# A change to a kernel

A Trainium2 kernel in Tile for eight cores. Each change is traced through the code before it is run; then its result is given, and at the end why.

## The inputs

From the reference program:

~~~python
D_MODEL = 1024
BATCH = 1
SEQ = 1024
DEPTH = 2
N_META = 16
BLOCK = 128
MLA_HEADS = 4
Q_LORA = 256
KV_LORA = 256
QK_NOPE = 128
QK_ROPE = 64
QK_HEAD = QK_NOPE + QK_ROPE
V_HEAD = 128
MLA_WIDTH = MLA_HEADS * V_HEAD
RET_HEADS = 4
RET_HEAD = 128
RET_WIDTH = RET_HEADS * RET_HEAD
MIX_WIDTH = MLA_WIDTH + RET_WIDTH
IN_SIZES = (Q_LORA, KV_LORA, QK_ROPE, RET_WIDTH, RET_WIDTH, RET_WIDTH, RET_WIDTH)
N_IN = sum(IN_SIZES)
D_FF = -(-(8 * D_MODEL) // (3 * 256)) * 256
ROPE_BASE = 10000.0
EPS = 1e-6
NEG_INF = -1e30
kernel_name = "hybrid_mla_retention_swiglu"
_drawn_inputs = setup_float32
def setup_float32(seed: int = 0) -> dict:
    key = jax.random.key(0)
    ks = jax.random.split(key, 20)
    def w(k, shape, fan_in):
        return jax.random.normal(k, shape, jnp.float32) * fan_in ** -0.5
    def gain(k, shape):
        return 1.0 + 0.02 * jax.random.normal(k, shape, jnp.float32)
    return {
        "x": jax.random.normal(ks[0], (BATCH, SEQ, D_MODEL), jnp.float32),
        "meta_tokens": jax.random.normal(ks[1], (N_META, D_MODEL), jnp.float32),
        "attn_norm_g": gain(ks[2], (DEPTH, D_MODEL)),
        "w_in": w(ks[3], (DEPTH, D_MODEL, N_IN), D_MODEL),
        "q_a_norm_g": gain(ks[4], (DEPTH, Q_LORA)),
        "w_q_b": w(ks[5], (DEPTH, Q_LORA, MLA_HEADS * QK_HEAD), Q_LORA),
        "kv_a_norm_g": gain(ks[6], (DEPTH, KV_LORA)),
        "w_kv_b": w(ks[7], (DEPTH, KV_LORA, MLA_HEADS * (QK_NOPE + V_HEAD)), KV_LORA),
        "q_norm_g": gain(ks[8], (DEPTH, QK_HEAD)),
        "k_norm_g": gain(ks[9], (DEPTH, QK_HEAD)),
        "mla_out_norm_g": gain(ks[10], (DEPTH, MLA_WIDTH)),
        "ret_norm_g": gain(ks[11], (DEPTH, RET_WIDTH)),
        "ret_norm_b": 0.02 * jax.random.normal(ks[12], (DEPTH, RET_WIDTH), jnp.float32),
        "w_out": w(ks[13], (DEPTH, MIX_WIDTH, D_MODEL), MIX_WIDTH),
        "ffn_norm_g": gain(ks[14], (DEPTH, D_MODEL)),
        "w_gate_up": w(ks[15], (DEPTH, D_MODEL, 2 * D_FF), D_MODEL),
        "w_down": w(ks[16], (DEPTH, D_FF, D_MODEL), D_FF),
    }
def setup_float32(seed=0):
    import zlib
    import numpy as np
    out = dict(_drawn_inputs(seed))
    spreads = {}
    factors = {'q_a_norm_g': 4.605,
     'q_norm_g': 4.995,
     'k_norm_g': 4.458,
     'mla_out_norm_g': 3.331,
     'ret_norm_g': 6.061,
     'ret_norm_b': 5.621,
     'ffn_norm_g': 3.393}
    for name, (base, spread) in spreads.items():
        noise = np.random.default_rng([zlib.crc32(name.encode()), seed]).standard_normal(out[name].shape)
        drawn = base * np.exp(spread * noise) if base else spread * noise
        out[name] = __import__('jax').numpy.asarray(drawn.astype(out[name].dtype))
    for name, factor in factors.items():
        out[name] = (out[name] * factor).astype(out[name].dtype)
    return out
def setup_inputs():
    return {k: jnp.asarray(v).astype(jnp.bfloat16) for k, v in setup_float32(0).items()}
~~~

## The kernel

This version passes the check below. Parts that the changes do not touch are left out, as marked.

~~~python
import ml_dtypes
import numpy as np
import concourse.bass as bass
import concourse.tile as tile
from concourse import mybir
F32 = mybir.dt.float32
BF = mybir.dt.bfloat16
FH = mybir.dt.float16
ACT = mybir.ActivationFunctionType
ALU = mybir.AluOpType
AX = mybir.AxisListType
ALL = ("core_a", "core_b", "hbm")
GROUPS = [list(range(8))]
T = 130
# ... lines 15 to 18 left out
def host_tables():
# ... lines 20 to 24 left out
    rope = np.zeros((8, 128, 4, T), np.float32)
    mask = np.zeros((8, 128, 1024), np.float32)
# ... lines 27 to 32 left out
    for c in range(8):
# ... lines 34 to 36 left out
        rope[c, :, 0] = np.tile(np.cos(am).T, (4, 1))
        rope[c, :, 1] = np.tile(np.sin(am).T, (4, 1))
        rope[c, :, 2] = np.tile(np.cos(ar).T, (2, 1))
        rope[c, :, 3] = np.tile(np.sin(ar).T, (2, 1))
        q = 128 * c + np.arange(128)
        mask[c] = np.where(q[:, None] >= np.arange(1024)[None], 0.0, NEG)
# ... lines 43 to 53 left out
    t["rope"] = rope.reshape(8 * 128, 4 * T)
    t["mask"] = mask.reshape(8 * 128, 1024).astype(ml_dtypes.bfloat16)
    t["percore"] = np.concatenate([coef, mmask, mdec], 2).reshape(8 * 128, 164)
    d = idx[None, :] - idx[:, None]
    dec = np.stack([np.where(d >= 0, np.exp(np.maximum(d, 0) * lg[h]), 0.0) * ks for h in range(4)], 1)
    xi = np.broadcast_to(np.stack([np.exp((idx + 1) * lg[h]) for h in range(4)])[None], (128, 4, 128))
# ... lines 60 to 66 left out
    t["cst"] = np.concatenate([a.reshape(128, -1) for a in (dec, xi, zeta, zm, reph)], 1).astype(np.float16)
    def rot(D, n):
        m = np.zeros((128, 128))
        for b in range(n):
            for i in range(D // 2):
                m[b * D + i, b * D + i + D // 2] = -1.0
                m[b * D + i + D // 2, b * D + i] = 1.0
        return m
    r64, r128 = rot(64, 2), rot(128, 1)
# ... lines 76 to 88 left out
def kernel(tc, ins, outs):
    nc = tc.nc
    V, S, G, P, SY = nc.vector, nc.scalar, nc.gpsimd, nc.tensor, nc.sync
    tabs = {k: nc.inline_tensor(np.ascontiguousarray(v), name="tab_" + k) for k, v in host_tables().items()}
    out = outs[0]
    pid = G.partition_id()
    from contextlib import ExitStack
    with ExitStack() as st:
        cp = st.enter_context(tc.sbuf_pool(name="cst", bufs=1))
        wp = st.enter_context(tc.sbuf_pool(name="wts", bufs=1))
# ... lines 99 to 109 stand in the diff
        def bc(ap, shape):
            return ap.to_broadcast(list(shape))
        st.enter_context(tc.manual_schedule(engines={mybir.EngineType.PE, mybir.EngineType.Activation, mybir.EngineType.DVE, mybir.EngineType.SP}))
        ones = cp.tile([128, 768], BF, name="ones")
        S.dma_start(out=ones[:], in_=tabs["ones"][:, :])
        xt = act("xt", [128, 1024], BF)
        SY.dma_start(out=xt[:], in_=ins["x"][0])
# ... lines 117 to 121 left out
        def warm(n):
            pw = mm([128, 512])
            for i in range(n):
                P.matmul(pw[:], dum[:, 0:128], dum[:], start=True, stop=True)
        ga1 = cp.tile([16, 128], BF, name="ga1")
        SY.dma_start(out=ga1[:], in_=ins["attn_norm_g"].rearrange("l (k p) -> (l k) p", p=128))
        mt = act("mt", [2, 1024], BF)
        S.dma_start(out=mt[:], in_=ins["meta_tokens"][:, :])
        S.preload_act_table_set("natural_log_exp_and_others")
        rope = cp.tile([128, 4, T], F32, name="rope")
        G.dma_start(out=rope[:].rearrange("p a t -> p (a t)"), in_=tabs["rope"][bass.ds(pid * 128, 128), :])
        ga2 = cp.tile([12, 256], BF, name="ga2")
        V.memset(ga2[:], 0.0)
        gb = cp.tile([40, 128], BF, name="gb")
        off = {"k_norm_g": 8, "q_norm_g": 10}
        S.dma_start(out=ga2[0:4, 0:128], in_=ins["kv_a_norm_g"].rearrange("l (k p) -> (l k) p", p=128))
        SY.dma_start(out=ga2[8:10, 0:192], in_=ins["k_norm_g"][:, :])
        mats = cp.tile([128, 640], FH, name="mats")
        S.dma_start(out=mats[:], in_=tabs["mats"][:, :])
        pc = cp.tile([128, 164], F32, name="pc")
        G.dma_start(out=pc[:], in_=tabs["percore"][bass.ds(pid * 128, 128), :])
        mask = cp.tile([128, 1024], BF, name="mask")
        G.dma_start(out=mask[:], in_=tabs["mask"][bass.ds(pid * 128, 128), :])
        S.dma_start(out=ga2[4:8, 0:128], in_=ins["q_a_norm_g"].rearrange("l (k p) -> (l k) p", p=128))
        S.dma_start(out=ga2[10:12, 0:192], in_=ins["q_norm_g"][:, :])
        cst = cp.tile([128, 1544], FH, name="cst")
        r = 0
        for n, k in (("mla_out_norm_g", 8), ("ret_norm_g", 8), ("ret_norm_b", 8), ("ffn_norm_g", 16)):
            G.dma_start(out=gb[r:r + k, :], in_=ins[n].rearrange("l (k p) -> (l k) p", p=128))
# ... lines 151 to 154 left out
        o1024, o256, o1 = [ones[:, 128 * i:128 * i + 128] for i in range(3)]
        opar = [ones[:, 384 + 128 * i:512 + 128 * i] for i in range(2)]
        identb = ones[:, 640:768]
        dec = cst[:, 0:512]
        xi = cst[:, 512:1024]
# ... lines 160 to 175 left out
        def gains(nm, g_, n, w_=1):
            gf = cp.tile([128, w_, n], F32, name=nm + "f")
            pg = mm([128, w_, n], BF)
            for i in range(w_):
                P.transpose(pg[:, i], g_[:, 128 * i:128 * i + 128], identb[0:n, 0:n])
            V.tensor_copy(out=gf[:], in_=pg[:])
            return gf[:].rearrange("p w n -> p (w n)")
        def diags(a, b):
            for i in range(a, b):
                V.tensor_scalar(diag[:, i, :], ident, pc[:, i:i + 1], None, op0=ALU.mult)
# ... lines 186 to 193 left out
        V.tensor_copy(out=h[:, 0:4, 0:128], in_=pst[0][:])
        S.copy(h[:, 4:8, 0:128], pst[1][:])
        V.tensor_copy(out=h[:, :, 128:130], in_=psm[:])
        GN = gains("ga1", ga1, 16)
        def ring(name, shape, tag="ring", bufs=7):
            return wp.tile(list(shape), BF, name=name, tag=tag, bufs=bufs)
        queue = []
        def wdma(out, in_):
            d = SY.dma_start(out=out, in_=in_)
            queue.append(d)
# ... lines 204 to 206 left out
        def wload(l):
            w = {}
            win = ins["w_in"][l].rearrange("(k p) n -> p k n", p=128)
            wa = wp.tile([128, 8, 576], BF, name="wa", tag="wa", bufs=1)
            wdma(wa[:, :, 256:576], win[:, :, 256:576])
            wkv = wp.tile([128, 2, 1024], BF, name="wkv", tag="wkv", bufs=1)
            wdma(wkv[:], ins["w_kv_b"][l].rearrange("(k p) n -> p k n", p=128))
            wdma(wa[:, :, 0:256], win[:, :, 0:256])
            wq = wp.tile([128, 2, 768], BF, name="wq", tag="wq", bufs=1)
            w["a"], w["kv"], w["q"] = wa, wkv, wq
            for i, nm in ((1, "rk"), (2, "rv"), (0, "rq"), (3, "rg")):
# ... lines 218 to 248 left out
        def powm(o, i, eps):
            S.activation(o, i, ACT.Ln, bias=epsc[:, 0:1] if eps == EPS else epsc[:, 1:2])
            S.activation(o, o, ACT.Exp, scale=-0.5)
        GRP = ((0, 3), (3, 3), (6, 2))
        class Norm:
            def __init__(self, gain, TT):
                self.gain, self.TT = gain, TT
                self.hg = act("hg", [128, 8, T], F32)
# ... lines 257 to 268 stand in the diff
            def finish(self):
                TT = self.TT
                warm(4)
                hn = act("hn", [128, 8, T], FH)
                rs = act("rs", [128, T], F32)
                powm(rs[:, 0:TT], self.ps[:, 0:TT], EPS)
                for a in range(0, 6, 2):
                    V.tensor_tensor(hn[:, a:a + 2, 0:TT], self.hg[:, a:a + 2, 0:TT],
                                    bc(rs[:, 0:TT].unsqueeze(1), [128, 2, TT]), op=ALU.mult)
                for k in (6, 7):
                    V.scalar_tensor_tensor(hn[:, k, 0:TT], h[:, k, 0:TT], self.gain[:, k:k + 1], rs[:, 0:TT], op0=ALU.mult, op1=ALU.mult)
                return hn
        def lin(ps, w, c0, n, src, t0, t1):
            for k in range(8):
                P.matmul(ps, w[:, k, c0:c0 + n], src[:, k, t0:t1], start=k == 0, stop=k == 7)
        na = Norm(GN[:, 0:8], T)
# ... lines 285 to 291 stand in the diff
        for l in range(2):
            first = l == 0
            TQ = T if first else 128
            hn = na.finish()
# ... lines 296 to 304 stand in the diff
                    for i in range(2):
                        lin(two(pb, j, TT)[:, i], w_[nm_], 256 * j + 128 * i, 128, hn, 0, TT)
            sqk = act("sqk", [128, 3, T], BF)
            sqq = act("sqq", [128, 2, T], BF)
            ckn = act("ckn", [128, 2, T], FH)
# ... lines 310 to 315 left out
            msend = act("msend", [2, 2, 512], FH)
            mvsend = act("mvsend", [2, 512], FH)
            rk_ = act("rk_", [128, 4, T], F32)
            sqn = act("sqn", [128, 4, T], BF)
            rqn = act("rqn", [128, 4, T], F32)
            sqn2 = act("sqn2", [128, 4, T], BF)
# ... lines 322 to 326 left out
            kh = act("kh", [128, 4, T], FH)
            qh = act("qh", [128, 4, T], FH)
# ... lines 329 to 331 left out
            for i in range(2):
                lin(pkv[:, i, :], w["a"], 256 + 128 * i, 128, hn, 0, T)
            lin(pkv[0:64, 2, :], w["a"], 512, 64, hn, 0, T)
            S.activation(sqk[:, 0:2, :], pkv[:, 0:2, :], ACT.Square)
            if first:
                V.tensor_copy(out=ga2[:, 192:256], in_=ga2[:, 128:192])
                GA = gains("ga2", ga2, 12, 2)
            V.tensor_scalar(kpe[:], pkv[0:64, 2, :], GA[0:64, 12 + ko + l:13 + ko + l], None, op0=ALU.mult)
            pcq = mm([128, 2, T])
            for i in range(2):
                lin(pcq[:, i, 0:TQ], w["a"], 128 * i, 128, hn, 0, TQ)
# ... lines 343 to 346 left out
            S.activation(sqk[0:64, 2, :], pkv[0:64, 2, :], ACT.Square)
            S.activation(sqq[:, :, 0:TQ], pcq[:, :, 0:TQ], ACT.Square)
            for k in range(2):
                V.scalar_tensor_tensor(ckn[:, k, :], pkv[:, k, :], GA[:, 2 * l + k:2 * l + k + 1], rkv[:], op0=ALU.mult, op1=ALU.mult)
            prd = mm([128, 2, T])
            P.matmul(prd[:, 0, :], dupT[0:64, :], kpe[:], start=True, stop=True)
            P.matmul(prd[:, 1, :], rdupT[0:64, :], kpe[:], start=True, stop=True)
# ... lines 354 to 360 stand in the diff
                linear(w, "rk", T, (0,), prk)
            pss2 = mm([128, T])
            for k in range(2):
                P.matmul(pss2[:, 0:TQ], o256, sqq[:, k, 0:TQ], start=k == 0, stop=k == 1)
            powm(rq_[:, 0:TQ], pss2[:, 0:TQ], EPS)
# ... lines 366 to 371 stand in the diff
                    hh = 2 * j + i
                    for k in range(2):
                        P.matmul(two(pk, j, T)[:, i], w["kv"][:, k, hh * 256:hh * 256 + 128], ckn[:, k, :], start=k == 0, stop=k == 1)
                S.activation(sqn[:, 2 * j:2 * j + 2, :], two(pk, j, T), ACT.Square)
            wv = w["kv"][:, :, :].rearrange("p k (h c) -> p k h c", h=4)
# ... lines 377 to 379 left out
            for j in range(2):
                psk = mm([128, 2, T])
                for i in range(2):
                    P.matmul(psk[:, i, :], o1, sqn[:, 2 * j + i, :], start=True, stop=False)
                    P.matmul(psk[:, i, :], o1[0:64, :], sqk[0:64, 2, :], start=False, stop=True)
                powm(rk_[:, 2 * j:2 * j + 2, :], psk[:], 192 * EPS)
                V.scalar_tensor_tensor(ksend[:, j, 0:2, :], two(pk, j, T), GA[:, ko + l:ko + l + 1],
                                       rk_[:, 2 * j:2 * j + 2, :], op0=ALU.mult, op1=ALU.mult)
                for p_ in range(2):
                    sl = slice(64 * p_, 64 * p_ + 64)
                    V.tensor_tensor(ksend[sl, j, 2, :], krr[sl, :], rk_[sl, 2 * j + p_, :], op=ALU.mult)
            S.copy(vsend[:], pv[:])
# ... lines 392 to 394 left out
            S.copy(mvsend[:], pvm[:])
            with tc.collective(replica_groups=GROUPS, shared_outs=[KT[:], VA[:], mallv[:]], sems=4, stream="kv") as cc:
                inc = []
                for j in range(2):
                    inc.append(cc.remote_dma_broadcast_einops(KT[:, j].rearrange("p r a t -> p r (a t)"),
# ... lines 400 to 402 left out
                inc.append(cc.remote_dma_broadcast_einops(VA[:], vsend[:], remote_sem=cc.sems[2], repeat="R p f -> S p R f"))
# ... lines 404 to 411 left out
            S.activation(sqr[:, :, 0:TQ], pqr[:, :, 0:TQ], ACT.Square)
            pq = big([128, 2, 512])
            for j in range(2):
                for i in range(2):
                    hh = 2 * j + i
# ... lines 417 to 423 stand in the diff
                pr = mm([128, 2, T])
                for i in range(2):
                    P.matmul(pr[:, i, 0:TT], r128T, src[:, 2 * j + i, 0:TT], start=True, stop=True)
                return pr
            def rope_out(o, ps, pr, j, TT, eng):
                t1 = act("t1", [128, 2, T], F32, bufs=2)
                t2 = act("t2", [128, 2, T], F32, bufs=2)
# ... lines 431 to 437 stand in the diff
            for j in range(2):
                psq = mm([128, 2, T])
                for i in range(2):
                    P.matmul(psq[:, i, 0:TQ], o1, sqn2[:, 2 * j + i, 0:TQ], start=True, stop=False)
                    P.matmul(psq[:, i, 0:TQ], opar[i], sqr[:, j, 0:TQ], start=False, stop=True)
                powm(rqn[:, 2 * j:2 * j + 2, 0:TQ], psq[:, :, 0:TQ], 192 * EPS)
            linear(w, "rv", T, (0,), prv)
            S.copy(rv16[:, 0:2, :], two(prv, 0, T))
            for j in range(2):
                V.scalar_tensor_tensor(qn[:, 2 * j:2 * j + 2, 0:TQ], two(pq, j, TQ), GA[:, qo + l:qo + l + 1],
                                       rqn[:, 2 * j:2 * j + 2, 0:TQ], op0=ALU.mult, op1=ALU.mult)
            for p_ in range(2):
                sl = slice(64 * p_, 64 * p_ + 64)
                V.scalar_tensor_tensor(qr16[sl, :, 0:TQ], pqr[sl, :, 0:TQ], GA[sl, 12 + qo + l:13 + qo + l], rqn[sl, p_::2, 0:TQ],
# ... lines 452 to 457 stand in the diff
            for i in range(4):
                P.transpose(pkt[:, i, :], kh[:, i, 0:128], ident)
            if first:
                V.tensor_copy(out=zeta[:], in_=cst[:, 1024:1032])
            V.tensor_tensor(kz[:], pkt[:], bc(zeta[:, 0:4].unsqueeze(2), [128, 4, 128]), op=ALU.mult)
            pv2 = mm([128, 4, 128], FH)
            for i in range(4):
                P.transpose(pv2[:, i, :], rv16[:, i, 0:128], ident)
            S.copy(rv[:], pv2[:])
            pm = mm([2, 8, 128], FH)
# ... lines 468 to 481 stand in the diff
                i2 = cc.remote_dma_broadcast_einops(UA[:], usend[:], remote_sem=cc.sems[1], repeat="R p f -> S p R f")
# ... lines 483 to 488 stand in the diff
            t1 = act("t1", [128, 2, T], F32, bufs=2)
            t2 = act("t2", [128, 2, T], F32, bufs=2)
            V.tensor_tensor(t1[:, :, 0:TQ], qr16[:, :, 0:TQ], bc(rope[:, 0:1, 0:TQ], [128, 2, TQ]), op=ALU.mult)
            V.tensor_tensor(t2[:, :, 0:TQ], prt[:, :, 0:TQ], bc(rope[:, 1:2, 0:TQ], [128, 2, TQ]), op=ALU.mult)
# ... lines 493 to 533 stand in the diff
            smm = act("smm", [128, 4, 16], F32)
            nb = act("nb", [128, 4], F32)
            ssum = act("ssum", [128, 8], F32)
            oss = act("oss", [128, 8], F32)
            y = act("y", [128, 8, T], FH)
            hd = {}
            def metascores():
# ... lines 541 to 544 left out
                V.tensor_reduce(mx[:], psm_[:], axis=AX.X, op=ALU.max)
                S.copy(smm[:], psm_[:])
            def scores(hh):
                pS = big([128, 1024])
                for a in range(2):
# ... lines 550 to 559 stand in the diff
                S.activation(pmz2[:, hh % 2, 0:16], smm[:, hh, :], ACT.Exp, bias=nb[:, hh:hh + 1], scale=sc, accum_out=ssum[:, 4 + hh:5 + hh])
                s_ = ssum[:, hh:hh + 1]
                hd["P", hh] = pr_
            def turn(hh):
                pT = mm([128, 8, 128], FH)
                for i in range(8):
                    P.transpose(pT[:, i, :], hd["P", hh][:, 128 * i:128 * i + 128], ident)
                P.transpose(hd["X"][:, hh, :], pmz2[:, hh % 2, :], ident)
                pt = act("pt", [128, 8, 128], FH, bufs=2)
                V.tensor_copy(out=pt[:], in_=pT[:])
                ptm = act("ptm", [128, 128], FH, bufs=2)
                V.tensor_copy(out=ptm[:], in_=hd["X"][:, hh, :])
                hd["T", hh] = (pt, ptm)
            def values(hh):
                pt, ptm = hd["T", hh]
                po = hd["O"][:, hh, :]
                P.matmul(po, ptm[:], mallv[:, 128 * hh:128 * hh + 128], start=True, stop=False)
                for i in range(8):
                    P.matmul(po, pt[:, i, :], VA[:, i, 128 * hh:128 * hh + 128], start=False, stop=i == 7)
            def rms_rows(po_, l2, ss, nm):
                junk = act("osq", [128, 128], BF)
                S.activation(junk[:], po_, ACT.Square, scale=128.0 ** -0.5, accum_out=ss)
                S.activation(ss, ss, ACT.Ln, bias=l2)
                S.activation(ss, ss, ACT.Exp, scale=-0.5)
                o = act(nm, [128, 128], FH, bufs=2)
                V.tensor_scalar(o[:], po_, ss, None, op0=ALU.mult)
                return o
            def onorm(hh):
                s_ = ssum[:, hh:hh + 1]
                V.tensor_tensor(s_, s_, ssum[:, 4 + hh:5 + hh], op=ALU.add)
                V.tensor_scalar(oss[:, 4 + hh:5 + hh], s_, s_, EPS, op0=ALU.mult, op1=ALU.mult)
                hd["N", hh] = rms_rows(hd["O"][:, hh, :], oss[:, 4 + hh:5 + hh], oss[:, hh:hh + 1], "on")
            def yout(hh):
                P.transpose(hd["X"][:, 4 + hh, :], hd["N", hh][:], ident)
                S.activation(y[:, hh, 0:128], hd["X"][:, 4 + hh, :], ACT.Copy, scale=GB[:, mo + hh:mo + hh + 1])
            def stack(src, nm):
                ps = mm([128, 128])
                for hh in range(4):
                    P.matmul(ps[:], reph[:, 128 * hh:128 * hh + 128], src[:, 128 * hh:128 * hh + 128], start=hh == 0, stop=hh == 3)
                b = act(nm, [128, 128], FH)
                V.tensor_copy(out=b[:], in_=ps[:])
                return b
            def gnorm(po_, nh, nm):
# ... lines 603 to 609 left out
                V.scalar_tensor_tensor(mv[:, 0:nh, 0], mv[:, 0:nh, 0], -1.0, mv[:, 0:nh, 1], op0=ALU.mult, op1=ALU.mult)
                o = act(nm, [128, 4, 128], FH)
                for i in range(nh):
                    S.activation(o[:, i, :], po_[:, i, :], ACT.Identity, scale=mv[:, i, 1:2], bias=mv[:, i, 0:1])
                return o
            def metastate():
                kmz = act("kmz", [128, 4, 128], FH)
                for i in range(4):
                    V.tensor_scalar(kmz[:, i, :], mall[:, 0, 128 * i:128 * i + 128], zeta[:, 4 + i:5 + i], None, op0=ALU.mult)
                pu0 = mm([128, 4, 128])
                for i in range(4):
                    P.matmul(pu0[:, i, :], kmz[:, i, :], mall[:, 1, 128 * i:128 * i + 128], start=True, stop=True)
                u0 = act("u0", [128, 4, 128], FH)
                S.copy(u0[:], pu0[:])
                return u0
            def state(u0):
                pst_ = mm([128, 4, 128])
                for i in range(4):
                    P.matmul(pst_[:, i, :], diag[:, i, :], u0[:, i, :], start=True, stop=False)
                    for c in range(8):
                        P.matmul(pst_[:, i, :], diag[:, 4 * c + 4 + i, :], UA[:, c, 128 * i:128 * i + 128], start=False, stop=c == 7)
                sst = act("sst", [128, 4, 128], FH)
                S.copy(sst[:], pst_[:])
                return sst
# ... lines 634 to 639 left out
            def yret(orn):
# ... lines 641 to 644 left out
                V.tensor_tensor(tt[:], prT[:], sg[:, :, 0:128], op=ALU.mult)
                V.tensor_tensor(y[:, 4:8, 0:128], tt[:], sgb[:, :, 0:128], op=ALU.add)
            def mq_scores():
                for i, src in enumerate((qn, qrz, qh)):
                    G.tensor_copy(out=qmz[:, i, :, 0:2], in_=src[:, :, 128:130])
                qm = [qmz[:, i].rearrange("p h i -> p (h i)") for i in range(3)]
                pm_ = mm([128, 4, 16])
                for hh in range(4):
                    P.matmul(pm_[:, hh, :], qm[0], KT[:, hh // 2, :, hh % 2, 128:130], start=True, stop=False)
                    P.matmul(pm_[:, hh, :], qm[1], KT[:, hh // 2, :, 2, 128:130], start=False, stop=True)
                smq = act("smq", [128, 64], F32)
                mq = act("mq", [128, 2], F32)
                V.tensor_tensor(smq[:], pm_[:].rearrange("p h k -> p (h k)"), mmask, op=ALU.add)
                V.tensor_reduce(mq[:, 0:1], smq[:], axis=AX.X, op=ALU.max)
                V.tensor_scalar(mq[:, 1:2], mq[:, 0:1], -sc, None, op0=ALU.mult)
                sume = act("sume", [128, 3], F32)
                S.activation(sz[:, 0, 0:64], smq[:], ACT.Exp, bias=mq[:, 1:2], scale=sc, accum_out=sume[:, 0:1])
                V.tensor_scalar(sume[:, 1:2], sume[:, 0:1], sume[:, 0:1], EPS, op0=ALU.mult, op1=ALU.mult)
                hd["vst"] = stack(mallv, "vst")
                return qm, sume
            def mq_ret(qm):
                pkm = mm([128, 4, 128], FH)
                for i in range(4):
                    P.transpose(pkm[:, i, :], mall[:, 0, 128 * i:128 * i + 128], ident)
                kmT = act("kmT", [128, 4, 16], FH)
                V.tensor_copy(out=kmT[:], in_=pkm[:, :, 0:16])
                hd["rst"] = stack(mall[:, 1], "rst")
                prm = mm([128, 64])
                P.matmul(prm[:], qm[2], kmT[:].rearrange("p h k -> p (h k)"), start=True, stop=True)
                V.tensor_tensor(sz[:, 1, 0:64], prm[:], mdec, op=ALU.mult)
            def mq_out():
                pzt = mm([128, 2, 128], FH)
                for i in range(2):
                    P.transpose(pzt[:, i, :], sz[:, i, :], ident)
                szt = act("szt", [128, 2, 128], FH)
                V.tensor_copy(out=szt[:], in_=pzt[:])
                pom = mm([128, 2, 128])
                P.matmul(pom[:, 0, :], szt[:, 0, :], hd["vst"][:], start=True, stop=True)
                P.matmul(pom[:, 1, :], szt[:, 1, :], hd["rst"][:], start=True, stop=True)
                return pom
            def mq_norm(pom, sume):
                onm = rms_rows(pom[:, 0, :], sume[:, 1:2], sume[:, 2:3], "onm")
                orm = gnorm(pom[:, 1:2, :], 1, "orm")
                return onm, orm
            def mq_y(onm, orm):
                pmT = mm([128, 2, 128], FH)
                P.transpose(pmT[:, 0, :], onm[:], ident)
                P.transpose(pmT[:, 1, :], orm[:, 0, :], ident)
                v0 = pmT[:, 0, :].rearrange("p (h i) -> p h i", h=4)
                v1 = pmT[:, 1, :].rearrange("p (h i) -> p h i", h=4)
                V.tensor_tensor(y[:, 0:4, 128:130], v0[:, :, 0:2], bc(GB[:, mo:mo + 4].unsqueeze(2), [128, 4, 2]), op=ALU.mult)
                tm = act("tm", [128, 4, 2], F32)
                V.tensor_tensor(tm[:], v1[:, :, 0:2], sg[:, :, 128:130], op=ALU.mult)
# ... lines 698 to 746 stand in the diff
                    for k in ks:
# ... lines 748 to 766 stand in the diff
                pg = mm([128, 2, T])
                pu_ = mm([128, 2, T])
                for j in range(2):
                    lin(pg[:, j, 0:TQ], w["g%d" % i], 128 * j, 128, hf, 0, TQ)
                for j in range(2):
                    lin(pu_[:, j, 0:TQ], w["g%d" % i], 256 + 128 * j, 128, hf, 0, TQ)
                th = act("th", [128, 2, T], F32, bufs=2)
                last_tanh = S.activation(th[:, :, 0:TQ], pg[:, :, 0:TQ], ACT.Tanh, scale=0.5)
                tg = act("tg", [128, 2, T], F32, bufs=2)
                V.scalar_tensor_tensor(tg[:, :, 0:TQ], th[:, :, 0:TQ], 1.0, pg[:, :, 0:TQ], op0=ALU.add, op1=ALU.mult)
                V.tensor_tensor(aa[:, 2 * i:2 * i + 2, 0:TQ], pu_[:, :, 0:TQ], tg[:, :, 0:TQ], op=ALU.mult)
            if first:
                pre = S.preload_act_table_set("natural_log_exp_and_others")
                tc.add_manual_dep(pre.ins, last_tanh.ins.name, mybir.DependencyInfo(mybir.DependencyClass.NoSync, mybir.DependencyReason.DATA),
                                  reason="table order")
                w2 = wload(1)
                na = Norm(GN[:, 8:16], T)
                pg3 = acc3()
                def down(g, ks):
                    o0, n = GRP[g]
                    for k in ks:
# ... lines 788 to 796 stand in the diff
                    down(g, range(16, 22))
                    V.scalar_tensor_tensor(h[:, o0:o0 + n, :], pg3[g][:, 0:n, :], 0.5, h[:, o0:o0 + n, :], op0=ALU.mult, op1=ALU.add)
# ... lines 799 to 804 stand in the diff
        hT = act("hT", [128, 1024], F32)
        for a in range(2):
            pf = mm([128, 4, 128])
# ... lines 808 to 815 stand in the diff
            for k in ks:
                P.matmul(pd[q], aa[:, k, 0:128], w["d%d" % (k // 4)][:, k % 4, 256 * q:256 * q + 256], start=k == 0, stop=k == 21)
        for k in range(16):
            for q in range(4):
                down2(q, range(k, k + 1))
        for q in range(4):
            down2(q, range(16, 22))
            V.scalar_tensor_tensor(om[:, q, :], pd[q], 0.5, hT[:, 256 * q:256 * q + 256], op0=ALU.mult, op1=ALU.add)
        evs = [ev[q // 2][:, q % 2] for q in range(4)]
        with tc.collective(replica_groups=GROUPS, shared_outs=evs, sems=4, stream="o") as cc:
            inc = [cc.remote_dma_broadcast_einops(evs[q], om[:, q, :], remote_sem=cc.sems[q], repeat="R p f -> S p R f") for q in range(4)]
# ... lines 827 to 830 left out
~~~

## The check

Each version is built for the chip and then run in the instruction-level simulator with its race detector on. The run must end, and the outputs must be finite and agree with the reference within bounds. A version can fail by a data race, a semaphore race, a deadlock, NaN or inf, wrong values, a read of memory that it has not written, or a refusal by the build. The simulator fills memory that was never written with NaN and refuses most reads of bytes that still belong to an earlier tile. Tile gives a tile its slot at its first write; tiles of one tag take their slots in the order in which the code first writes them, while other ready work may be reordered; a deadlock over slots is found when the kernel is built. The race detector takes semaphore waits and drains, with what follows from them, as order. Queue order serves between TensorE's matmuls and transposes, except in the row-tile case below; on another engine it does not order a compute instruction's write after an earlier compute instruction's read, whatever the distance. It also counts as data races, when nothing orders them, two engines on one PSUM bank and 32-partition quadrant, reads included; two matmuls from different row tiles of one tiling mode into one bank and quadrant; and two Pool instructions in which different Q7 cores both read or both write the same 16 partitions, the cores being counted from each operand's start partition. A wait on an engine's compute instruction covers its earlier compute instructions. Most reads of SBUF or PSUM bytes last written under another tensor's name are refused, padding included.

## Change 1, to the kernel above

~~~diff
--- before.py
+++ after.py
@@ -99,11 +99,12 @@
         ap_ = st.enter_context(tc.sbuf_pool(name="act", bufs=1))
         pp = st.enter_context(tc.psum_pool(name="ps", bufs=1))
         def mm(shape=(128, 512), dt=F32, n=None):
-            return pp.tile(list(shape), dt, name="mm", tag="mm", bufs=4)
+            return pp.tile(list(shape), dt, name="mm", tag="mm", bufs=6)
         def big(shape, dt=F32):
-            return pp.tile(list(shape), dt, name="big", tag="big", bufs=2)
+            return pp.tile(list(shape), dt, name="big", tag="big", bufs=1)
         SH = {"kh16": ("x16", 2), "rv16": ("x16", 2), "qh16": ("x16", 2), "rk_": ("rn", 1), "rqn": ("rn", 1), "sqn": ("sqn", 1),
-              "sqn2": ("sqn", 1), "xt": ("b2k", 2), "mt": ("b2k", 2), "sq": ("b2k", 2), "om": ("b2k", 2), "hT": ("hg", 1), "identf": ("on", 2)}
+              "sqn2": ("sqn", 1), "xt": ("b2k", 2), "mt": ("b2k", 2), "sq": ("b2k", 2), "om": ("b2k", 2), "hT": ("hg", 1), "identf": ("on", 2),
+              "sS0": ("aa", 1), "sS1": ("hg", 1)}
         def act(name, shape, dt, bufs=1):
             tag, bufs = SH.get(name, (name, bufs))
             return ap_.tile(list(shape), dt, name=name, tag=tag, bufs=bufs)
@@ -257,12 +258,12 @@
                 self.sq = act("sq", [128, 8, T], BF)
                 self.ps = None
             def feed(self, a, n):
-                TT = self.TT
-                S.activation(self.sq[:, a:a + n, 0:TT], h[:, a:a + n, 0:TT], ACT.Square)
+                S.activation(self.sq[:, a:a + n, 0:self.TT], h[:, a:a + n, 0:self.TT], ACT.Square)
+            def sums(self, a, n):
                 if self.ps is None:
                     self.ps = mm([128, T])
                 for k in range(a, a + n):
-                    P.matmul(self.ps[:, 0:TT], o1024, self.sq[:, k, 0:TT], start=k == 0, stop=k == 7)
+                    P.matmul(self.ps[:, 0:self.TT], o1024, self.sq[:, k, 0:self.TT], start=k == 0, stop=k == 7)
             def scale(self, a, n, eng):
                 eng.tensor_tensor(self.hg[:, a:a + n, 0:self.TT], h[:, a:a + n, 0:self.TT],
                                 bc(self.gain[:, a:a + n].unsqueeze(2), [128, n, self.TT]), op=ALU.mult)
@@ -285,7 +286,8 @@
         w = wload(0)
         na.feed(0, 4)
         na.feed(4, 4)
-        warm(3)
+        na.sums(0, 4)
+        na.sums(4, 4)
         na.scale(0, 3, V)
         na.scale(3, 3, V)
         S.dma_start(out=cst[:], in_=tabs["cst"][:, :])
@@ -296,9 +298,18 @@
             KT = wp.tile([128, 2, 8, 3, T], FH, name="KT", tag="kt", bufs=1)
             VA = wp.tile([128, 8, 512], FH, name="VA", tag="vu", bufs=2)
             UA = wp.tile([128, 8, 512], FH, name="UA", tag="vu", bufs=2)
+            if first:
+                dg = iter(range(0, 36, 4))
+            def diag_step():
+                if first:
+                    i = next(dg, None)
+                    if i is not None:
+                        diags(i, i + 4)
             ko, qo = off["k_norm_g"], off["q_norm_g"]
             go, bo = off["ret_norm_g"] + 4 * l, off["ret_norm_b"] + 4 * l
             def two(t, j, TT):
+                if isinstance(t, list):
+                    return t[j][:, :, 0:TT]
                 return t[:, j, 0:2 * T].rearrange("p (a t) -> p a t", a=2)[:, :, 0:TT]
             def linear(w_, nm_, TT, js, pb):
                 for j in js:
@@ -354,7 +365,8 @@
             for i in range(2):
                 V.tensor_tensor(kr[:, i, :], prd[:, i, :], rope[:, i, :], op=ALU.mult)
             V.tensor_tensor(krr[:], kr[:, 0, :], kr[:, 1, :], op=ALU.add)
-            prk = big([128, 2, 512])
+            diag_step()
+            prk = [mm([128, 2, T])]
             if first:
                 warm(2)
             else:
@@ -366,6 +378,7 @@
             for k in range(2):
                 V.scalar_tensor_tensor(cqn[:, k, 0:TQ], pcq[:, k, 0:TQ], GA[:, 4 + 2 * l + k:5 + 2 * l + k], rq_[:, 0:TQ],
                                        op0=ALU.mult, op1=ALU.mult)
+            diag_step()
             pk = big([128, 2, 512])
             for j in range(2):
                 for i in range(2):
@@ -417,7 +430,10 @@
                     for k in range(2):
                         P.matmul(two(pq, j, TQ)[:, i], w["q"][:, k, hh * 128:hh * 128 + 128], cqn[:, k, 0:TQ], start=k == 0, stop=k == 1)
                 S.activation(sqn2[:, 2 * j:2 * j + 2, 0:TQ], two(pq, j, TQ), ACT.Square)
+            prk.append(mm([128, 2, T]))
             linear(w, "rk", T, (0, 1) if first else (1,), prk)
+            diag_step()
+            diag_step()
             for j in range(2):
                 S.copy(kh16[:, 2 * j:2 * j + 2, :], two(prk, j, T))
             def rot(src, j, TT):
@@ -431,7 +447,7 @@
                 V.tensor_tensor(t1[:, :, 0:TT], ps, bc(rope[:, 2:3, 0:TT], [128, 2, TT]), op=ALU.mult)
                 V.tensor_tensor(t2[:, :, 0:TT], pr[:, :, 0:TT], bc(rope[:, 3:4, 0:TT], [128, 2, TT]), op=ALU.mult)
                 eng.tensor_tensor(o[:, 2 * j:2 * j + 2, 0:TT], t1[:, :, 0:TT], t2[:, :, 0:TT], op=ALU.add)
-            prv = big([128, 2, 512])
+            prv = [mm([128, 2, T]), mm([128, 2, T])]
             for j in range(2):
                 pr = rot(kh16, j, T)
                 rope_out(kh, two(prk, j, T), pr, j, T, V)
@@ -452,6 +468,8 @@
                                        op0=ALU.mult, op1=ALU.mult)
             linear(w, "rv", T, (1,), prv)
             S.copy(rv16[:, 2:4, :], two(prv, 1, T))
+            diag_step()
+            diag_step()
             kz = act("kz", [128, 4, 128], FH)
             rv = act("rv", [128, 4, 128], FH)
             pkt = mm([128, 4, 128], FH)
@@ -468,14 +486,12 @@
             for i in range(4):
                 P.transpose(pm[:, i, :], kh[:, i, 128:130], ident)
                 P.transpose(pm[:, 4 + i, :], rv16[:, i, 128:130], ident)
-            S.copy(msend[:].rearrange("p a f -> p (a f)"), pm[:].rearrange("p a f -> p (a f)"))
-            prq = big([128, 2, 512])
-            linear(w, "rq", TQ, (0,), prq)
             pu = mm([128, 4, 128])
             for i in range(4):
                 P.matmul(pu[:, i, :], kz[:, i, :], rv[:, i, :], start=True, stop=True)
             usend = act("usend", [128, 512], FH)
             S.copy(usend[:], pu[:].rearrange("p a f -> p (a f)"))
+            S.copy(msend[:].rearrange("p a f -> p (a f)"), pm[:].rearrange("p a f -> p (a f)"))
             with tc.collective(replica_groups=GROUPS, shared_outs=[mall[:], UA[:]], sems=2, stream="u") as cc:
                 i1 = cc.remote_dma_broadcast_einops(mall[0:16].rearrange("p a f -> p (a f)"), msend[:].rearrange("p a f -> p (a f)"),
                                                     remote_sem=cc.sems[0], repeat="R p f -> S (R p) f")
@@ -483,6 +499,7 @@
                 cc.wait_inc(cc.sems[0], i1, acquire=[mall[:]])
                 cc.wait_inc(cc.sems[1], i2, acquire=[UA[:]])
             fload(l, w)
+            diag_step()
             prt = mm([128, 2, T])
             for j in range(2):
                 P.matmul(prt[:, j, 0:TQ], r64T, qr16[:, j, 0:TQ], start=True, stop=True)
@@ -493,41 +510,47 @@
             for p_ in range(2):
                 sl = slice(64 * p_, 64 * p_ + 64)
                 V.tensor_tensor(qrz[sl, p_::2, 0:TQ], t1[sl, :, 0:TQ], t2[sl, :, 0:TQ], op=ALU.add)
-            linear(w, "rq", TQ, (1,), prq)
+            diag_step()
+            if first:
+                GB = gains("gb", gb, 40)
             qh16 = act("qh16", [128, 4, T], FH)
-            for j in range(2):
-                S.copy(qh16[:, 2 * j:2 * j + 2, 0:TQ], two(prq, j, TQ))
-            prg = big([128, 2, 512])
-            linear(w, "rg", TQ, (0,), prg)
-            for j in range(2):
-                pr = rot(qh16, j, TQ)
-                rope_out(qh, two(prq, j, TQ), pr, j, TQ, V)
             qx = act("qx", [128, 4, 128], FH)
-            G.tensor_tensor(qx[:], qh[:, :, 0:128], xi.rearrange("p (h t) -> p h t", h=4), op=ALU.mult)
-            linear(w, "rg", TQ, (1,), prg)
             sg = act("sg", [128, 4, T], F32)
             sgb = act("sgb", [128, 4, T], F32)
-            for j in range(2):
-                V.tensor_scalar(sg[:, 2 * j:2 * j + 2, 0:TQ], two(prg, j, TQ), -40.0, None, op0=ALU.max)
-            if first:
-                GB = gains("gb", gb, 40)
-                diags(0, 36)
-            def silu_gate():
-                for j in range(2):
-                    th = act("th", [128, 2, T], F32, bufs=2)
-                    sj = sg[:, 2 * j:2 * j + 2, 0:TQ]
-                    S.activation(th[:, :, 0:TQ], sj, ACT.Exp, scale=-1.0)
-                    S.activation(th[:, :, 0:TQ], th[:, :, 0:TQ], ACT.Ln, bias=1.0)
-                    S.activation(th[:, :, 0:TQ], th[:, :, 0:TQ], ACT.Exp, scale=-1.0)
-                    G.tensor_tensor(sj, th[:, :, 0:TQ], sj, op=ALU.mult)
-                G.tensor_tensor(sgb[:, :, 0:TQ], sg[:, :, 0:TQ], bc(GB[:, bo:bo + 4].unsqueeze(2), [128, 4, TQ]), op=ALU.mult)
-                G.tensor_tensor(sg[:, :, 0:TQ], sg[:, :, 0:TQ], bc(GB[:, go:go + 4].unsqueeze(2), [128, 4, TQ]), op=ALU.mult)
-            silu_gate()
-            psr = mm([128, 4, 128])
-            for i in range(4):
-                P.matmul(psr[:, i, :], kh[:, i, 0:128], qh[:, i, 0:128], start=True, stop=True)
             srt = act("srt", [128, 4, 128], FH)
-            V.tensor_tensor(srt[:], psr[:], dec.rearrange("p (h t) -> p h t", h=4), op=ALU.mult)
+            def rq_lin(j):
+                ps = mm([128, 2, T])
+                for i in range(2):
+                    lin(ps[:, i, 0:TQ], w["rq"], 256 * j + 128 * i, 128, hn, 0, TQ)
+                S.copy(qh16[:, 2 * j:2 * j + 2, 0:TQ], ps[:, :, 0:TQ])
+            def rq_rot(j):
+                pr = rot(qh16, j, TQ)
+                t1 = act("t1", [128, 2, T], F32, bufs=2)
+                t2 = act("t2", [128, 2, T], F32, bufs=2)
+                V.tensor_tensor(t1[:, :, 0:TQ], qh16[:, 2 * j:2 * j + 2, 0:TQ], bc(rope[:, 2:3, 0:TQ], [128, 2, TQ]), op=ALU.mult)
+                V.tensor_tensor(t2[:, :, 0:TQ], pr[:, :, 0:TQ], bc(rope[:, 3:4, 0:TQ], [128, 2, TQ]), op=ALU.mult)
+                V.tensor_tensor(qh[:, 2 * j:2 * j + 2, 0:TQ], t1[:, :, 0:TQ], t2[:, :, 0:TQ], op=ALU.add)
+                G.tensor_tensor(qx[:, 2 * j:2 * j + 2], qh[:, 2 * j:2 * j + 2, 0:128], xi.rearrange("p (h t) -> p h t", h=4)[:, 2 * j:2 * j + 2],
+                                op=ALU.mult)
+            def rg_lin(j):
+                ps = mm([128, 2, T])
+                for i in range(2):
+                    lin(ps[:, i, 0:TQ], w["rg"], 256 * j + 128 * i, 128, hn, 0, TQ)
+                V.tensor_scalar(sg[:, 2 * j:2 * j + 2, 0:TQ], ps[:, :, 0:TQ], -40.0, None, op0=ALU.max)
+            def silu_gate(j):
+                th = act("th", [128, 2, T], F32, bufs=2)
+                sj = sg[:, 2 * j:2 * j + 2, 0:TQ]
+                S.activation(th[:, :, 0:TQ], sj, ACT.Exp, scale=-1.0)
+                S.activation(th[:, :, 0:TQ], th[:, :, 0:TQ], ACT.Ln, bias=1.0)
+                S.activation(th[:, :, 0:TQ], th[:, :, 0:TQ], ACT.Exp, scale=-1.0)
+                G.tensor_tensor(sj, th[:, :, 0:TQ], sj, op=ALU.mult)
+                G.tensor_tensor(sgb[:, 2 * j:2 * j + 2, 0:TQ], sj, bc(GB[:, bo + 2 * j:bo + 2 * j + 2].unsqueeze(2), [128, 2, TQ]), op=ALU.mult)
+                G.tensor_tensor(sj, sj, bc(GB[:, go + 2 * j:go + 2 * j + 2].unsqueeze(2), [128, 2, TQ]), op=ALU.mult)
+            def inner():
+                psr = mm([128, 4, 128])
+                for i in range(4):
+                    P.matmul(psr[:, i, :], kh[:, i, 0:128], qh[:, i, 0:128], start=True, stop=True)
+                V.tensor_tensor(srt[:], psr[:], dec.rearrange("p (h t) -> p h t", h=4), op=ALU.mult)
             sc = float(192.0 ** 0.5)
             mo = off["mla_out_norm_g"] + 4 * l
             mx = act("mx", [128, 4], F32)
@@ -550,10 +573,11 @@
                     P.matmul(pS[:, 512 * a:512 * a + 512], qn[:, hh, 0:128], KT[:, hh // 2, 4 * a:4 * a + 4, hh % 2, 0:128], start=True, stop=False)
                     P.matmul(pS[:, 512 * a:512 * a + 512], qrz[:, hh, 0:128], KT[:, hh // 2, 4 * a:4 * a + 4, 2, 0:128], start=False, stop=True)
                 mh = act("mh", [128, 1], F32, bufs=2)
-                V.tensor_tensor_reduce(out=pS[:], in0=pS[:], in1=mask[:], scale=1.0, scalar=mx[:, hh:hh + 1], op0=ALU.add, op1=ALU.max,
+                sS = act("sS%d" % (hh % 2), [128, 1024], F32)
+                V.tensor_tensor_reduce(out=sS[:], in0=pS[:], in1=mask[:], scale=1.0, scalar=mx[:, hh:hh + 1], op0=ALU.add, op1=ALU.max,
                                        accum_out=mh[:])
                 V.tensor_scalar(nb[:, hh:hh + 1], mh[:], -sc, None, op0=ALU.mult)
-                hd["S", hh] = pS
+                hd["S", hh] = sS
             def probs(hh):
                 pr_ = act("pr_", [128, 1024], FH, bufs=2)
                 S.activation(pr_[:], hd["S", hh][:], ACT.Exp, bias=nb[:, hh:hh + 1], scale=sc, accum_out=ssum[:, hh:hh + 1])
@@ -698,49 +722,58 @@
                 V.tensor_tensor(y[:, 4:8, 128:130], tm[:], sgb[:, :, 128:130], op=ALU.add)
             metascores()
             scores(0)
+            rq_lin(0)
+            rq_lin(1)
+            rq_rot(0)
+            rq_rot(1)
+            probs(0)
             scores(1)
-            probs(0)
-            if first:
-                qm, sume = mq_scores()
+            diag_step()
             hd["X"] = mm([128, 8, 128], FH)
             hd["O"] = mm([128, 4, 128])
             turn(0)
+            rg_lin(0)
             probs(1)
             scores(2)
             values(0)
+            onorm(0)
+            silu_gate(0)
             turn(1)
-            onorm(0)
+            rg_lin(1)
+            inner()
             probs(2)
             scores(3)
-            u0 = metastate()
             values(1)
             yout(0)
-            if first:
-                mq_ret(qm)
+            onorm(1)
+            silu_gate(1)
+            if first:
+                qm, sume = mq_scores()
             turn(2)
-            onorm(1)
             probs(3)
-            sst = state(u0)
+            u0 = metastate()
             values(2)
             yout(1)
+            onorm(2)
+            if first:
+                mq_ret(qm)
+            sst = state(u0)
+            turn(3)
+            values(3)
+            if first:
+                pom = mq_out()
             orn = cross(sst)
-            turn(3)
-            onorm(2)
-            values(3)
             yout(2)
+            onorm(3)
+            if first:
+                onm, orm = mq_norm(pom, sume)
             yret(orn)
             if first:
-                pom = mq_out()
-                onorm(3)
-                onm, orm = mq_norm(pom, sume)
-            else:
-                onorm(3)
+                mq_y(onm, orm)
             def acc3():
-                pa, pb = big([128, 2, 512]), big([128, 2, 512])
-                return [(pa[:, 0], pa[:, 1], pb[:, 0])[g][:, 0:3 * T].rearrange("p (a t) -> p a t", a=3) for g in range(3)]
+                return [mm([128, 3, T]) for g in range(3)]
             nf = Norm(GB[:, off["ffn_norm_g"] + 8 * l:off["ffn_norm_g"] + 8 * l + 8], TQ)
             pg3 = acc3()
-            order = (4, 5, 6, 7, 0, 1, 2, 3)
             def wout(ks, gs=(0, 1, 2)):
                 for g in gs:
                     o0, n = GRP[g]
@@ -748,19 +781,21 @@
                         for i in range(n):
                             oc = o0 + i
                             wt = w["o0"][:, k - 4] if k >= 4 else w["o1"][:, k]
-                            P.matmul(pg3[g][:, i, 0:TQ], wt[:, 128 * oc:128 * oc + 128], y[:, k, 0:TQ], start=k == 4 and i == 0, stop=k == 3 and i == n - 1)
-            if first:
-                mq_y(onm, orm)
-            wout(order[0:4])
-            wout(order[4:7])
+                            P.matmul(pg3[g][:, i, 0:TQ], wt[:, 128 * oc:128 * oc + 128], y[:, k, 0:TQ], start=k == 4 and i == 0,
+                                     stop=k == 3 and i == n - 1)
+            wout((4, 5, 6, 7))
+            wout((0, 1, 2))
+            yout(3)
             warm(2)
-            yout(3)
             for g, (o0, n) in enumerate(GRP):
-                wout(order[7:8], (g,))
+                wout((3,), (g,))
                 V.tensor_tensor(h[:, o0:o0 + n, 0:TQ], h[:, o0:o0 + n, 0:TQ], pg3[g][:, 0:n, 0:TQ], op=ALU.add)
                 nf.feed(o0, n)
                 if g < 2:
                     nf.scale(o0, n, (G, V)[g])
+            warm(3)
+            for o0, n in GRP:
+                nf.sums(o0, n)
             hf = nf.finish()
             aa = act("aa", [128, 22, T], BF)
             for i in range(11):
@@ -788,9 +823,7 @@
                         for i in range(n):
                             P.matmul(pg3[g][:, i, :], w["d%d" % (k // 4)][:, k % 4, 128 * (o0 + i):128 * (o0 + i) + 128], aa[:, k, :],
                                      start=k == 0 and i == 0, stop=k == 21 and i == n - 1)
-                for g in range(3):
-                    down(g, range(1))
-                for k in range(1, 16):
+                for k in range(16):
                     for g in range(3):
                         down(g, range(k, k + 1))
                 for g, (o0, n) in enumerate(GRP):
@@ -799,6 +832,10 @@
                     na.feed(o0, n)
                     if g < 2:
                         na.scale(o0, n, (G, V)[g])
+                    if g:
+                        na.sums(*GRP[g - 1])
+                warm(3)
+                na.sums(*GRP[2])
                 w = w2
         identf = act("identf", [128, 128], F32)
         V.tensor_copy(out=identf[:], in_=identb)
@@ -808,8 +845,7 @@
             for k in range(4):
                 P.transpose(pf[:, k, :], h[:, 4 * a + k, 0:128], identf[:])
             S.copy(hT[:, 512 * a:512 * a + 512], pf[:].rearrange("p a f -> p (a f)"))
-        pds = [big([128, 2, 512]), big([128, 2, 512])]
-        pd = [pds[q // 2][:, q % 2, 0:256] for q in range(4)]
+        pd = [mm([128, 256])[:] for q in range(4)]
         ev = [wp.tile([128, 2, 8, 256], BF, name="ev0", tag="wa", bufs=1), wp.tile([128, 2, 8, 256], BF, name="ev1", tag="vu", bufs=2)]
         om = act("om", [128, 4, 256], BF)
         def down2(q, ks):
~~~

### Trace

1. Hunks in order.
   - Tag `mm` goes from 4 to 6 one-bank slots, and `big` from 2 to 1 two-bank slot. `sS0` joins tag `aa`, and `sS1` joins `hg`.
   - `Norm.feed` loses its matmuls to a new `sums`, and the start calls `na.sums` twice instead of `warm(3)`.
   - `diag_step` spreads `diags(0, 36)`.
   - `two` accepts a list, and `prk` and `prv` become lists of `mm` tiles.
   - The `msend` copy moves after `usend`, and `GB` is built earlier.
   - The rq, rg, silu and inner parts become functions called between attention heads.
   - `scores` writes its masked result to SBUF `sS`. The head schedule is reordered.
   - `acc3` uses three `mm` tiles, and `pd` uses four.
   - `nf.sums` and `na.sums` follow the feeds.

2. PSUM total: 6 × 1 + 1 × 2 = 8 banks, against 4 × 1 + 2 × 2 = 8 before. The Trainium skill's PSUM page gives 8 banks of 2 KiB. The widest new `mm` shape is [128,3,130] F32 = 1560 bytes, which is one bank. It fits.

3. Does the single `big` slot deadlock? PE, ACT and DVE keep code order, so it is enough that every earlier `big` tile's last access lies above a first write in the code.
   - `pk` is last read by the `ksend` operations, above `pq`.
   - `pq` is last read by the `qn` loop, above `scores(0)`.
   - `pS` of head 0 is now last read by `tensor_tensor_reduce(out=sS[:], in0=pS[:], ...)`, since `hd["S", hh] = sS`. `scores(1)` therefore gets the slot from DVE work already above it, and likewise heads 2 and 3.
   - No printed use keeps two `big` tiles live.

4. Is `mm` with six slots enough in the projections? Layer 1 is tighter, because `prk[0]` is written early by `linear(w, "rk", T, (0,), prk)`.
   - Around that point the live tiles are `pcq`, `prk[0]` and `pss2`, with `prd` already read by the `kr` products.
   - Then come `pv`, `pvm`, two `psk` and `prk[0]`, five if the first two are `mm`. Their definitions are left out. The old version held everything except `prk` in four slots, so one extra tile gives at most five.
   - Later come `pqr`, `prk[0]`, `prk[1]` and `pr`, four, or five with the next `pr`. `prk[j]` is finished by `rope_out`.
   - Then `prv[0]`, `pqr`, two `psq` and `prv[1]` make five.
   - At the transposes `pkt`, `pv2`, `pm` and `pu` are live, four, with `pm` held longer until the moved `msend` copy, which is still before any later PE need. The count stays within six.

5. `mm` during attention. X and O take slots at their first writes, in `turn(0)` after `pT` and in `values(0)`.
   - `rg_lin(0)` holds one until its `V.tensor_scalar`.
   - A middle trip has X, O, `pT` of head 1, `rg_lin(1)`'s `ps` and `psr`: five at most, the last three each drained directly below its write.
   - With `mq_ret`: X, O, `pkm`, `ps`, `prm`, then `pst_`. `pkm` and `ps` are copied before `prm`, so fewer are held at once.
   - Last part: X, O, `pom`, then `cross`. Its PSUM lines are left out; `yret` then takes one.
   - `acc3` then needs three: X waits for `yout(3)`, and O has ended at `onorm(3)`, giving four, plus `warm(2)`, then `nf.ps`.
   - Every slot wait points upward in the code, so no cycle forms.

6. Accumulation flags. The PSUM page says a first matmul clears bits over the whole bank on its quadrants.
   - `pg3[g]` starts only at `k == 4 and i == 0`, and the tuple `(4, 5, 6, 7)` begins there. Columns i = 1 and 2 meet clear bits and overwrite; k = 5..7, 0..2 and 3 add.
   - `down` begins at k = 0 in the same way.
   - In `lin` each i finishes all eight k before the next start, so the cleared bits hurt nothing.
   - `pd[q]` has a bank each. `na.ps` runs k = 0..2, 3..5, 6..7 in order, with start at 0 and stop at 7. The sums come out whole.

7. `sS` slots. `sS0` is 4096 bytes inside `aa`'s 22·130·2 = 5720, and `sS1` is 4096 inside `hg`'s 4160, so there is no growth.
   - Does `sS1` meet a live `hg`? `na.hg` is last read in `na.finish`, far above `scores(1)`.
   - `scores(2)` writes `sS0` after `probs(0)`, and `scores(3)` writes `sS1` after `probs(1)`.
   - `nf.scale` first writes the next `hg` after `probs(3)`, and `aa` is written in the FFN after `probs(2)`.
   - In layer 1, `aa` of layer 0 has ended in `down`.
   - All 1024 columns of `sS` are written before `S.activation(pr_[:], hd["S", hh][:], ...)`. No stale name is read.
   - Operands are one PSUM input, one SBUF input and an SBUF output, within the one-PSUM-input rule for VectorE.

8. Is `diag` complete before `state`? `range(0, 36, 4)` has nine values. The calls come after `krr`, after `cqn`, two after rk, two after rv, after `fload`, after `qrz` and after `scores(1)`: 1 + 1 + 2 + 2 + 1 + 1 + 1 = 9. The last gives `diags(32, 36)`, above `sst = state(u0)`. In layer 1 `first` is false and the table is reused. The count closes exactly.

9. New names and moved reads.
   - `GB` is built below `qrz` and first read by `silu_gate(0)` and `yout(0)`.
   - `qh16` is copied by `rq_lin`, read by `rot` and `t1` over 0:TQ, and both j are done before `inner` and `mq_scores`. `qx` is written in two halves before `cross`.
   - `sg` half j is written by `rg_lin(j)` before `silu_gate(j)`, and both precede `yret` and `mq_y`.
   - `u0`, `qm`, `sume` and `pom` are each assigned above use. `orn` precedes `yret`.
   - `y` rows 4..7 are done before the first `wout`, rows 0..2 before `wout((0, 1, 2))`, and row 3 by `yout(3)` before `wout((3,), (g,))`. Columns 128:130 come from `mq_y` above all of them.
   - `"on"` has two slots: `onorm(2)` reuses head 0's after `yout(0)`, and `onorm(3)` head 1's after `yout(1)`.

10. Do the moved weight reads block SP? `fload(l, w)` waits on ring slots that `rq_lin` and `rg_lin` now release later. PE order remains rk, rv, rq, rg, as loaded, and those weights are queued before `fload`. No SP load below `fload` is needed by `rq_lin`. The body of `fload` is left out, so only the printed dependency can be judged. It shows no loop.

11. Pool and collectives. The per-half `silu_gate` reads `sj` into `sgb`, then overwrites `sj`. That write after read is on one engine, and Tile tracks it through the tile history. All operands start at partition 0, so Q7 cores keep their own partitions, and none is in PSUM. The `msend` copy still stands above the `u` collective, whose waits and `acquire` lists are untouched.

12. ACT and DVE reading O or X while PE writes other columns share a bank. `onorm(0)` against `values(1)` is such a pair, and the PSUM page makes it a collision if unordered. Both go through one tile, which Tile serialises per bank between engines. Ordered.

13. Weighing: no certain fault was found. The riskiest new access is the reuse of `hg` by `sS1` together with the one-slot `big`. It is closed by `hd["S", hh] = sS`, with `probs(1)` above `scores(3)` and `probs(3)` above `nf.scale`. What risk is left lies in slot counts around unprinted `mm` tiles. The forecast is a pass.

Verdict before the run: it passes the check (chance of passing: 86 in 100).

### Result

The version passed the check.

## Why change 1 passed

A near version read memory that it had not written, or went out of bounds:

~~~text
concourse.bass_interp.WorkerFailure: Worker process crashed during simulation: 1 (exit code 1), 2 (exit code 1), 4 (exit code 1), 5 (exit code 1), 7 (exit code 1), 8 (exit code 1)
Worker 1 raised RuntimeError: Attempt to read data for sbuf tensor diag_157 (id: 26) accessed memory that's uninitialized
(The other workers' errors are in this exception's `raised`, and on stderr.)
~~~

From that version to this one:

~~~diff
--- before.py
+++ after.py
@@ -300,10 +300,10 @@
             UA = wp.tile([128, 8, 512], FH, name="UA", tag="vu", bufs=2)
             if first:
-                dg = iter(range(0, 36, 3))
+                dg = iter(range(0, 36, 4))
             def diag_step():
                 if first:
                     i = next(dg, None)
                     if i is not None:
-                        diags(i, i + 3)
+                        diags(i, i + 4)
             ko, qo = off["k_norm_g"], off["q_norm_g"]
             go, bo = off["ret_norm_g"] + 4 * l, off["ret_norm_b"] + 4 * l
~~~

The easiest place to break was the splitting of `diags(0, 36)`. `state` reads `diag[:, i, :]` and `diag[:, 4 * c + 4 + i, :]` for c up to 7 and i up to 3, so it needs entries 0 to 35, and after the change only `diag_step` writes them. Each call takes one value from the iterator, and the code calls it nine times before `sst = state(u0)`: one after `krr`, one after `cqn`, two after rk, two after rv, one after `fload`, one after `qrz`, one after `scores(1)`.

With `iter(range(0, 36, 4))` and `diags(i, i + 4)` the nine calls write 36 entries, 0 to 35. Layer 1 reuses the table.

The near version had `range(0, 36, 3)` and `diags(i, i + 3)`. That iterator holds twelve values, but nine calls use only the first nine and write entries 0 to 26. Entries 27 to 35 stay unwritten. In code order the first bad read is i = 0, c = 6, entry 28. This fits "sbuf tensor diag_157 (id: 26) accessed memory that's uninitialized"; the message does not print the entry, so 28 is likely.

The deciding rule comes from the check and the message: a matmul's read of unwritten memory, as here of `diag`, is refused. The nine calls come from the code. Too few calls raise nothing, because no line checks that the iterator is used up; `next(dg, None)` hides the opposite mismatch, too many calls.

On a chip. No chip run of this version is shown, and a pass in the simulator leaves that open.

The trace in hindsight. The forecast was right. Step 8 decided it: its 1 + 1 + 2 + 2 + 1 + 1 + 1 = 9 calls and final `diags(32, 36)` recount correctly.

Step 6 is false for the first norm: "`na.ps` runs k = 0..2, 3..5, 6..7". Layer 0 runs `na.sums(0, 4)` and `na.sums(4, 4)`, so k = 0..3 then 4..7; the quoted split belongs to the norm built at the end of layer 0. Its conclusion on start and stop stands.

Step 4's "at most five" rested partly on an inference about the left-out definitions of `pv` and `pvm`, step 5 on the left-out body of `cross`, and step 10 on that of `fload`. The pass settles the slot doubt for this build. Step 13 put the main risk at `sS1` and `big`; the near run shows a failure at `diag` instead.

To carry over. When one full table build is split into steps spread over the code, multiply the calls that run before the first reader by the entries per call and compare with the highest index read plus one, since values left in the iterator raise no error.
